# A change to a kernel

A Trainium2 kernel in Tile. Each change is traced through the code before it is run; then its result is given, and at the end why.

## The inputs

From the reference program:

~~~python
D_MODEL = 1024
BATCH = 1
SEQ = 512
DEPTH = 2
MIX_WIDTH = 2 * D_MODEL
N_GROUPS = 4
GROUP_WIDTH = MIX_WIDTH // N_GROUPS
N_IN_SPLITS = 10
IN_WIDTH = N_IN_SPLITS * GROUP_WIDTH
EPS = 1e-6
S5_CH = 16
S5_GROUPS = GROUP_WIDTH // S5_CH
S5_STATE = 64
S5_DT_MIN = 1e-3
S5_DT_MAX = 1e-1
DA_HEADS = 4
DA_HEAD_DIM = GROUP_WIDTH // DA_HEADS // 2
DA_V_DIM = 2 * DA_HEAD_DIM
ROPE_THETA = 500000.0
ROPE_DIMS = DA_HEAD_DIM // 4
Q_BLOCK = 128
LRU_BLOCKS = 8
LRU_BLOCK_DIM = GROUP_WIDTH // LRU_BLOCKS
LRU_C = 8.0
CONV_WIDTH = 4
MEM_TOKENS = 256
MEM_HEADS = 4
MEM_HEAD_DIM = GROUP_WIDTH // MEM_HEADS
kernel_name = "hymba_s5_diffattn_rglru_memory"
F32 = jnp.float32
~~~

The reference program's inputs, by name, type and shape:

~~~text
x: float32 [1, 512, 1024]
mem: float32 [1, 256, 1024]
positions: int32 [1, 512]
norm_g: float32 [2, 1024]
w_in: float32 [2, 1024, 5120]
w_out: float32 [2, 2048, 1024]
s5_lambda_re: float32 [2, 32, 64]
s5_lambda_im: float32 [2, 32, 64]
s5_log_dt: float32 [2, 32]
s5_b_re: float32 [2, 32, 64, 16]
s5_b_im: float32 [2, 32, 64, 16]
s5_c_re: float32 [2, 32, 16, 64]
s5_c_im: float32 [2, 32, 16, 64]
s5_d: float32 [2, 32, 16]
s5_w_glu: float32 [2, 512, 1024]
da_lambda_q1: float32 [2, 64]
da_lambda_k1: float32 [2, 64]
da_lambda_q2: float32 [2, 64]
da_lambda_k2: float32 [2, 64]
da_subln_g: float32 [2, 128]
lru_conv_w: float32 [2, 4, 512]
lru_conv_b: float32 [2, 512]
lru_w_a: float32 [2, 8, 64, 64]
lru_b_a: float32 [2, 512]
lru_w_x: float32 [2, 8, 64, 64]
lru_b_x: float32 [2, 512]
lru_lambda: float32 [2, 512]
mem_norm_g: float32 [2, 1024]
w_mem_kv: float32 [2, 1024, 1024]
final_norm_g: float32 [1024]
~~~

## The kernel

This version passes the check below. Parts that the changes do not touch are left out, as marked.

~~~python
import math
from contextlib import ExitStack
import numpy as np
import concourse.bass as bass
import concourse.tile as tile
from concourse import mybir
from concourse._compat import with_exitstack
F32 = mybir.dt.float32
F32R = mybir.dt.float32r
BF16 = mybir.dt.bfloat16
I32 = mybir.dt.int32
AF = mybir.ActivationFunctionType
ALU = mybir.AluOpType
AX = mybir.AxisListType
P = 128
D = 1024
L = 512
NT = L // P
DEPTH = 2
GW = 512
EPS = 1e-6
MEMT = 256
T = 4
NC = L // T
ROPE_THETA = 500000.0
ORDER = ["q v k kv cx au cg bg mq ag mg gl oAM0 oAM1 oBC0 oBC1".split(),
         "q k cx v kv au mq bg mg ag cg gl oAM0 oAM1 oBC0 oBC1".split()]
C_ID, C_DM, C_IF, C_KEEP, C_CM, C_END = 0, 128, 144, 152, 152, 280
def shape_constants():
    c = np.zeros((P, C_END), np.float32)
    c[:, C_ID:C_ID + 128] = np.eye(P)
    dm = np.zeros((2, T, 16, 16), np.float32)
    dm[:, 0] = np.eye(16)
    c[:, C_DM:C_DM + 16] = dm.reshape(P, 16)
    q, k = np.arange(P)[:, None], np.arange(P)[None, :]
    c[:, C_CM:C_CM + 128] = np.where(k > q, np.float32(-1e30), np.float32(0))
    c[:, C_IF:C_IF + 8] = (np.float32(ROPE_THETA)
                           ** (-np.arange(0, 16, 2, dtype=np.float32) / np.float32(16)))[None]
    return c
MEM_AHEAD = 2
BD_AHEAD = 3
S5P_AT = 2
D_MEM = (3, 2, 1)
D_S5 = (1, 1, 2, 2, 1, 2)
D_AT = 2
class Streams:
    def __init__(self):
        self.now = 0
        self.hook = lambda: None
        self.live = {}
    def start(self, name, gen):
        self.live[name] = [gen, self.now]
    def step(self, name):
        s = self.live[name]
        try:
            d = next(s[0])
            s[1] = self.now + (1 if d is None else d)
        except StopIteration:
            del self.live[name]
    def tick(self):
        self.now += 1
        self.hook()
        for name in list(self.live):
            if name in self.live and self.live[name][1] <= self.now:
                self.step(name)
    def join(self, *names):
        while any(n in self.live for n in names):
            self.tick()
@with_exitstack
def tile_kernel(ctx: ExitStack, tc: tile.TileContext, A, out):
    nc = tc.nc
    V, S, G, PE = nc.vector, nc.scalar, nc.gpsimd, nc.tensor
    const = ctx.enter_context(tc.tile_pool(name="const", bufs=1))
    wpool = ctx.enter_context(tc.tile_pool(name="wpool", bufs=2))
    big = ctx.enter_context(tc.tile_pool(name="big", bufs=14))
    mid = ctx.enter_context(tc.tile_pool(name="mid", bufs=4))
    sm2 = ctx.enter_context(tc.tile_pool(name="sm2", bufs=10))
    tiny = ctx.enter_context(tc.tile_pool(name="tiny", bufs=2))
    ps = ctx.enter_context(tc.tile_pool(name="ps", bufs=1, space=bass.MemoryType.PSUM))
    uid = [0]
    def nm(s):
        uid[0] += 1
        return f"{s}_{uid[0]}"
    def b8(shape, name, dtype=F32):
        return big.tile(shape, dtype, tag="b8", name=nm(name))
    def b4(shape, name, dtype=F32):
        return mid.tile(shape, dtype, tag="b4", name=nm(name))
    def b2(shape, name, dtype=F32):
        return sm2.tile(shape, dtype, tag="b2", name=nm(name))
    def ti(n, name):
        return tiny.tile([P, n], F32, tag=name, name=nm(name))
    def acc(shape=(P, 512)):
        return ps.tile(list(shape), F32, tag="acc", bufs=4, name=nm("acc"))
    def sc2(shape):
        return ps.tile(list(shape), F32, tag="sc", bufs=1, name=nm("sc"))
    def tp(shape=(P, 4, 128)):
        return ps.tile(list(shape), F32, tag="tp", bufs=2, name=nm("tp"))
    def ms(shape):
        return ps.tile(list(shape), F32, tag="tp", bufs=2, name=nm("ms"))
# ... lines 100 to 104 left out
    NRAW, NHI, NLO = 2, 3, 3
    def w_dma(upto):
        while loaded[0] < min(upto, len(pieces)):
            w_load(loaded[0])
            loaded[0] += 1
    def w_load(i):
        src = pieces[i]
        raw = wpool.tile([P, 1024], F32, tag="raw", bufs=NRAW, name=nm("raw"))
        if len(src.shape) == 3:
            nc.sync.dma_start(out=raw.rearrange("p (a b) -> p a b", a=src.shape[1]), in_=src)
        else:
            dst = raw.rearrange("p (a b c) -> p a b c", a=src.shape[1], b=src.shape[2])
            for j in range(src.shape[2]):
                nc.sync.dma_start(out=dst[:, :, j], in_=src[:, :, j])
        wbuf[i] = raw
    def w_split(i, pool_):
        while split[pool_] < min(i + 1, len(pieces)):
            j = split[pool_]
            split[pool_] += 1
            if pool_ == "hi":
                hi = wpool.tile([P, 1024], F32R, tag="whi", bufs=NHI, name=nm("whi"))
                S.copy(hi, wbuf[j])
                wbuf[j] = (wbuf[j], hi)
            else:
                w_split(j, "hi")
                raw, hi = wbuf[j]
                lo = wpool.tile([P, 1024], F32R, tag="wlo", bufs=NLO, name=nm("wlo"))
# ... lines 132 to 134 left out
    def w_use(i):
        w_split(i + NHI - 1, "hi")
        w_split(i + NLO - 1, "lo")
        return wbuf.pop(i)
    xr = A["x"].rearrange("o (t p) d -> p (o t) d", p=P)
    xd = ctx.enter_context(tc.tile_pool(name="xd", bufs=1, space=bass.MemoryType.DRAM)).tile([L, D], F32, tag="xd", name="xd")
    xdr = xd.rearrange("(t p) d -> p t d", p=P)
    xt = {}
    def new_x():
        xt[0] = b8([P, 2, D], "x")
        xt[1] = b8([P, 2, D], "x")
    def xs(t):
        return xt[t // 2][:, t % 2, :]
    new_x()
    cst = const.tile([P, C_KEEP], F32, tag="cst", name="cst")
# ... lines 150 to 152 left out
    def kview(w):
        return w.rearrange("(k p) c -> p k c", p=P)
    w_in, w_out = A["w_in"], A["w_out"]
    plan = []
    COL = {n: i * GW for i, n in enumerate(["au", "ag", "q", "k", "v", "bg", "cx", "cg", "mq", "mg"])}
    def add(l, n, u, ps_):
        plan.append((l, n, u, list(range(len(pieces), len(pieces) + len(ps_)))))
        pieces.extend(ps_)
    def cm_pieces(w, c0):
        v = kview(w[:, c0:c0 + 256])
        return [v[:, 0:4], v[:, 4:8]]
    def tm_pieces(w, c0):
        v = kview(w[:, c0:c0 + 512])
        return [v[:, 2 * i:2 * i + 2] for i in range(v.shape[1] // 2)]
    for l in range(DEPTH):
        for n in ORDER[l]:
            if n == "kv":
                for u in range(2):
                    add(l, "mk", u, cm_pieces(A["w_mem_kv"][l], 256 * u))
                add(l, "mv", 0, tm_pieces(A["w_mem_kv"][l], 512))
            elif n == "gl":
                w = A["s5_w_glu"][l].rearrange("(k p) (s c) -> p k s c", p=P, s=2)
                for u in range(2):
                    add(l, "gl", u, [w[:, 2 * i:2 * i + 2, :, 256 * u:256 * u + 256] for i in range(2)])
            elif n[0] == "o":
                ps_ = []
                for g in n[1:3]:
                    r0 = 512 * "ABCM".index(g)
                    ps_ += tm_pieces(w_out[l, r0:r0 + 512], 512 * int(n[3]))
                add(l, "o", n[1:], ps_)
            elif n in ("q", "k", "v", "au"):
                add(l, n, 0, tm_pieces(w_in[l], COL[n]))
            else:
                for u in range(2):
                    add(l, n, u, cm_pieces(w_in[l], COL[n] + 256 * u))
    eps_t = const.tile([P, 1], F32, tag="eps", name="eps")
    V.memset(eps_t, EPS)
    sq0 = ti(1, "sq0")
    S.activation(sq0, eps_t, AF.Sqrt)
    posi = const.tile([P, NT], I32, tag="posi", name="posi")
    nc.sync.dma_start(out=xs(0), in_=xr[:, 0, :])
    S.dma_start(out=grow, in_=A["norm_g"][0:1, :])
    ident = cst[:, C_ID:C_ID + 128]
    nc.sync.dma_start(out=cst[:, C_ID:C_KEEP], in_=A["consts"][:, C_ID:C_KEEP])
    for t in range(1, NT):
# ... lines 198 to 200 left out
    for half in range(2):
        PE.matmul(gnp[:, half], one, grow[:, 512 * half:512 * half + 512], start=True, stop=True)
    gnb = gnp.rearrange("p a b -> p (a b)")
    nc.sync.dma_start(out=posi, in_=A["positions"].rearrange("o (t p) -> p (o t)", p=P))
# ... lines 205 to 220 left out
    for i, n in enumerate(["da_lambda_q1", "da_lambda_k1", "da_lambda_q2", "da_lambda_k2"]):
        nc.sync.dma_start(out=dal[:, i], in_=A[n].partition_broadcast(P))
    def rstd_of(src, width, junk):
        ss = ti(1, "ss")
        S.activation(junk, src, AF.Square, accum_out=ss)
        sd = ti(1, "sd")
        S.activation(sd, ss, AF.Sqrt, scale=1.0 / width, bias=eps_t)
        r = ti(1, "rstd")
        V.reciprocal(r, sd)
        return r
    def norm_h(t):
        h = b4([P, D], "h")
        r = rstd_of(xs(t), D, h)
        scale_h(h, t, r)
        return h
    def scale_h(h, t, r):
        for half in range(2):
            c = slice(512 * half, 512 * half + 512)
            V.scalar_tensor_tensor(out=h[:, c], in0=xs(t)[:, c], scalar=r, in1=cur["gnb"][:, c], op0=ALU.mult, op1=ALU.mult)
    lastins = {}
    def transpose_split(h, hi, lo, c0):
        for half in range(2):
            pt = tp()
            for k in range(4):
                kk = half * 4 + k
                lastins["pe"] = PE.transpose(pt[:, k, :], h[:, kk * 128:(kk + 1) * 128], ident)
            dh = hi[half][:, :, c0:c0 + 128]
            lastins["act"] = S.copy(dh, pt)
            lastins["dve"] = V.tensor_tensor(out=lo[half][:, :, c0:c0 + 128], in0=pt, in1=dh, op=ALU.subtract)
    cur = {"gnb": gnb}
    def new_hT():
        cur["hi"] = [b8([P, 4, L], "hThi", F32R), b8([P, 4, L], "hThi", F32R)]
        cur["lo"] = [b8([P, 4, L], "hTlo", F32R), b8([P, 4, L], "hTlo", F32R)]
# ... lines 254 to 266 left out
    pv = const.tile([P, DEPTH, 81], F32, tag="pv", name="pv")
    S.copy(pv, pvp)
    lre, lim = pv[:, :, 0:16], pv[:, :, 16:32]
    def c32(name, n=16):
        return const.tile([P, DEPTH, n], F32, tag=name, name=name)
    def tt(o, a, b, op):
        V.tensor_tensor(out=o, in0=a, in1=b, op=op)
# ... lines 274 to 279 left out
    dsum = const.tile([P, 2, DEPTH], F32, tag="dsum", name="dsum")
# ... lines 281 to 288 left out
    S.activation(e4, e4, AF.Exp, scale=-1.0)
    ang = b2([P, 64], "ang")
    posf = const.tile([P, NT], F32, tag="posf", name="posf")
# ... lines 292 to 296 left out
    MAGIC = 12582912.0
# ... lines 298 to 311 left out
    sn = const.tile([P, 64], F32, tag="sn", name="sn")
    cs = const.tile([P, 64], F32, tag="cs", name="cs")
    S.activation(sn, ang, AF.Sin)
    S.activation(cs, ang, AF.Sin, scale=0.5)
# ... lines 316 to 321 left out
    apr = const.tile([P, DEPTH, 16, 5], F32, tag="apr", name="apr")
    api = const.tile([P, DEPTH, 16, 5], F32, tag="api", name="api")
# ... lines 324 to 327 left out
    apr2 = const.tile([P, 32, 4], F32, tag="apr2", name="apr2")
    api2 = const.tile([P, 32, 4], F32, tag="api2", name="api2")
    nlam = const.tile([P, DEPTH], F32, tag="nlam", name="nlam")
    sbg = const.tile([P, DEPTH], F32, tag="sbg", name="sbg")
    hb = c32("hb", 8)
    def params():
# ... lines 334 to 337 left out
        def cmul(o, a, b):
            tt(tA, apr[:, :, :, a], apr[:, :, :, b], ALU.mult)
            tt(tB, api[:, :, :, a], api[:, :, :, b], ALU.mult)
            tt(apr[:, :, :, o], tA, tB, ALU.subtract)
            tt(tA, apr[:, :, :, a], api[:, :, :, b], ALU.mult)
            tt(tB, api[:, :, :, a], apr[:, :, :, b], ALU.mult)
            tt(api[:, :, :, o], tA, tB, ALU.add)
# ... lines 345 to 352 left out
        def dbl(co, so, ci, si):
            tt(tA, si, si, ALU.mult)
            V.scalar_tensor_tensor(out=tB, in0=si, scalar=2.0, in1=ci, op0=ALU.mult, op1=ALU.mult)
            V.tensor_scalar(out=co, in0=tA, scalar1=-2.0, scalar2=1.0, op0=ALU.mult, op1=ALU.add)
            V.tensor_copy(so, tB)
# ... lines 358 to 364 left out
        V.reciprocal(rden, rden)
        V.tensor_scalar(out=nr, in0=apr[:, :, :, 1], scalar1=1.0, scalar2=None, op0=ALU.subtract)
        tt(tA, nr, lre, ALU.mult)
        tt(tB, ni, lim, ALU.mult)
# ... lines 369 to 371 left out
        tt(tB, nr, lim, ALU.mult)
        tt(tA, tA, tB, ALU.subtract)
        tt(f_im, tA, rden, ALU.mult)
        yield
        yield
        tt(nlam, dsum[:, 1, :], dsum[:, 0, :], ALU.subtract)
        LAM_INIT = [0.8 - 0.6 * math.exp(-0.3 * l) for l in range(DEPTH)]
        for l in range(DEPTH):
            V.tensor_scalar(out=nlam[:, l:l + 1], in0=nlam[:, l:l + 1], scalar1=-LAM_INIT[l], scalar2=None, op0=ALU.add)
        for l in range(DEPTH):
            V.tensor_scalar(out=sbg[:, l:l + 1], in0=pv[:, l, 32:33], scalar1=0.5 * (1.0 - LAM_INIT[l]), scalar2=None, op0=ALU.mult)
        V.tensor_scalar(out=z4, in0=e4, scalar1=2.0, scalar2=None, op0=ALU.add)
        V.reciprocal(z4, z4)
        tt(z4, z4, e4, ALU.mult)
        tt(zz, z4, z4, ALU.mult)
        V.tensor_scalar(out=pl, in0=zz, scalar1=2.0 / 17, scalar2=2.0 / 15, op0=ALU.mult, op1=ALU.add)
        for n in (13, 11, 9, 7, 5, 3, 1):
            if n in (11, 5):
                yield
            tt(pl, pl, zz, ALU.mult)
            V.tensor_scalar(out=pl, in0=pl, scalar1=2.0 / n, scalar2=None, op0=ALU.add)
        tt(pl, pl, z4, ALU.mult)
        V.tensor_scalar(out=cpos, in0=llam, scalar1=-1.0, scalar2=0.0, op0=ALU.mult, op1=ALU.max)
        tt(cpos, cpos, pl, ALU.add)
        V.tensor_scalar(out=hb, in0=pv[:, :, 53:61], scalar1=0.5, scalar2=None, op0=ALU.mult)
        V.tensor_scalar(out=cneg, in0=cpos, scalar1=-4.0, scalar2=None, op0=ALU.mult)
        V.tensor_scalar(out=cpos, in0=cpos, scalar1=4.0, scalar2=None, op0=ALU.mult)
    idb = const.tile([P, P], BF16, tag="idb", name="idb")
    cmb = const.tile([P, P], BF16, tag="cmb", name="cmb")
    V.tensor_copy(idb, ident)
    V.tensor_copy(cmb, cmk)
    nsum = const.tile([P, NT], F32, tag="nsum", name="nsum")
    mrs = const.tile([P, 2], F32, tag="mrs", name="mrs")
    WT = [const.tile([P, 4, 2, 64], F32, tag=f"WT{i}", name=f"WT{i}") for i in range(2)]
    VV = [const.tile([P, 4, 2, T, 16], F32, tag=f"VV{i}", name=f"VV{i}") for i in range(2)]
    MT = const.tile([P, 2, T, 4, 16], F32, tag="MT", name="MT")
    for t_ in WT + VV + [MT]:
        G.memset(t_, 0.0)
    late.close()
    def cm_block(rhs, nk, evac, ids, ncol=L):
        hi, lo = rhs
        a = [acc(), acc()]
        nh = nk // 2
        for hf, pid in enumerate(ids):
            whi, wlo = (w.rearrange("p (k c) -> p k c", k=nh) for w in w_use(pid))
            for j in range(2):
                c = slice(j * 128, (j + 1) * 128)
                i = 0
                for kk in range(nh):
                    k = hf * nh + kk
                    for w, h in ((whi, hi), (whi, lo), (wlo, hi)):
                        PE.matmul(a[j][:, :ncol], w[:, kk, c], h(k), start=(hf == 0 and i == 0),
                                  stop=(hf == 1 and i == 3 * nh - 1))
                        i += 1
                if hf == 1:
                    evac(j, a[j])
                yield
    def tm_block(lhs, evac, ids, tiles=NT, late=False):
        hi, lo = lhs
        a = [acc() for _ in range(tiles)]
        np_ = len(ids)
        wv = {}
        def mm(p, t):
            whi, wlo = wv[p]
            for kk in range(2):
                k = 2 * p + kk
                for i, (h, w) in enumerate(((hi, whi), (hi, wlo), (lo, whi))):
                    PE.matmul(a[t], h(k, t), w[:, kk, :], start=(p == 0 and kk == 0 and i == 0),
                              stop=(p == np_ - 1 and kk == 1 and i == 2))
            if p == np_ - 1:
                evac(t, a[t])
        def take(p):
            wv[p] = [w.rearrange("p (k c) -> p k c", k=2) for w in w_use(ids[p])]
        for p in range(np_ - 2 if late else np_):
            take(p)
            for t in range(tiles):
                mm(p, t)
                if t % 2 == 1:
                    yield
        if late:
            take(np_ - 2)
            take(np_ - 1)
            for t in range(tiles):
                mm(np_ - 2, t)
                mm(np_ - 1, t)
                yield
    def h_cm():
        hi, lo = cur["hi"], cur["lo"]
        return (lambda k: hi[k // 4][:, k % 4, :]), (lambda k: lo[k // 4][:, k % 4, :])
    def h_tm():
        hi, lo = cur["hi"], cur["lo"]
        return ((lambda k, t: hi[k // 4][:, k % 4, t * 128:(t + 1) * 128]),
                (lambda k, t: lo[k // 4][:, k % 4, t * 128:(t + 1) * 128]))
    def h_au():
        hi = [a.rearrange("p k (c s) -> p k s c", s=T) for a in cur["hi"]]
        lo = [a.rearrange("p k (c s) -> p k s c", s=T) for a in cur["lo"]]
        return ((lambda k, t: hi[k // 4][:, k % 4, t, :]), (lambda k, t: lo[k // 4][:, k % 4, t, :]))
    def qk_evac(dst):
        def f(t, a):
            z = b2([P, 8, 64], "qz")
            S.copy(z, a.rearrange("p (m d) -> p m d", d=64))
            z12 = z[:, :, 0:16].rearrange("p m (s f) -> p m s f", f=8)
            ca = rcos[:, t, :].unsqueeze(1).unsqueeze(1).to_broadcast([P, 8, 2, 8])
            sa = rsin[:, t, :].unsqueeze(1).unsqueeze(1).to_broadcast([P, 8, 2, 8])
            rab = b2([P, 2, 8, 2, 8], "rab")
            ra, rb = rab[:, 0], rab[:, 1]
            tt(ra, z12, ca, ALU.mult)
            tt(rb, z12, sa, ALU.mult)
            tt(z12[:, :, 0, :], ra[:, :, 0, :], rb[:, :, 1, :], ALU.subtract)
            tt(z12[:, :, 1, :], ra[:, :, 1, :], rb[:, :, 0, :], ALU.add)
            pend.append((dst, t, z, st.now))
        return f
    pend = []
    def flush_qk():
        while pend and st.now - pend[0][3] >= 2:
            dst, t, z, _ = pend.pop(0)
            pt = tp()
            for j in range(4):
                PE.transpose(pt[:, j, :], z[:, 2 * j:2 * j + 2, :].rearrange("p m d -> p (m d)"), ident)
            ts = slice(t * 128, (t + 1) * 128)
            if len(dst) == 1:
                S.copy(dst[0][:, :, ts], pt)
            else:
                for m in range(2):
                    own, oth = slice(m * 64, m * 64 + 64), slice(64 - m * 64, 128 - m * 64)
                    S.copy(dst[m][own, :, ts], pt[own])
                    tt(dst[m][oth, :, ts], pt[own], dst[m][own, :, ts], ALU.subtract)
    st.hook = flush_qk
    def attention(l, R):
# ... lines 501 to 505 left out
        oss = const.tile([P, 16], F32, tag="oss", name=nm("oss"))
# ... lines 507 to 509 left out
        live = {}
        qs_ = {}
        def q_parts(i):
            qi = qT[:, :, i * 128:(i + 1) * 128]
            qh = b4([P, 2, 4, 128], "qh", F32R)
            ql = b4([P, 2, 4, 128], "ql", F32R)
            for m in range(2):
                own, oth = slice(m * 64, m * 64 + 64), slice(64 - m * 64, 128 - m * 64)
                S.copy(qh[own, m], qi[own])
                S.copy(qh[oth, m], qi[own])
                tt(ql[own, m], qi[own], qh[own, m], ALU.subtract)
                tt(ql[oth, m], qi[own], qh[own, m], ALU.subtract)
            qs_[i] = (qh, ql)
        def scores(n):
            i, h = items[n]
            N = (i + 1) * 128
            M = max(N, 256)
# ... lines 527 to 550 left out
        def ptrans(n):
            i, h = items[n]
            e, rc, _ = live[n]
            pt = tp()
            for j in range(i + 1):
                PE.transpose(pt[:, j, :], e[:, 0, j * 128:(j + 1) * 128], ident)
            pT = b2([P, 4, 128], "pT")
            S.copy(pT[:, :i + 1, :], pt[:, :i + 1, :])
            live[n] = (None, rc, pT)
        def av(n):
            i, h = items[n]
            _, rc, pT = live.pop(n)
            a = ms((P, 128))
            for j in range(i + 1):
                PE.matmul(a, pT[:, j, :], v[:, j, h * 128:(h + 1) * 128], start=(j == 0), stop=(j == i))
            S.activation(o[:, h, i * 128:(i + 1) * 128], a, AF.Copy, scale=rc[:, 0:1])
            jk = b2([P, 128], "jk")
            S.activation(jk, a, AF.Square, scale=rc[:, 0:1], accum_out=oss[:, i * 4 + h:i * 4 + h + 1])
# ... lines 569 to 576 left out
    def attention_fin(l, R):
        o, oss, gate = R["o"], R["oss"], R["bg"]
        sd = const.tile([P, 16], F32, tag="osd", name=nm("osd"))
        S.activation(sd, oss, AF.Sqrt, scale=1.0 / 128, bias=eps_t)
        rs = const.tile([P, 16], F32, tag="ors", name=nm("ors"))
# ... lines 582 to 592 left out
    def gate_evac(g, u):
        def f(j, a):
            th = b2([P, L], "th")
            S.activation(th, a, AF.Tanh, scale=0.5)
            V.scalar_tensor_tensor(out=g[:, 2 * u + j, :], in0=th, scalar=1.0, in1=a, op0=ALU.add, op1=ALU.mult)
        return f
    def lru(l, R):
        while "par" in st.live:
            yield
        bd = R["bd"]
        xc = R["xc"]
        r_ = b8([P, 4, L], "lr")
        i_ = b8([P, 4, L], "li")
        for c in range(4):
            xh = b2([P, L], "xh", F32R)
            xl = b2([P, L], "xl", F32R)
            S.copy(xh, xc[:, c, :])
            tt(xl, xc[:, c, :], xh, ALU.subtract)
            for w, dst in enumerate((r_, i_)):
                p_ = tp((P, L))
                bh, bl = bd[w]
                PE.matmul(p_, bh[:, c, :], xh, start=True, stop=False)
                PE.matmul(p_, bh[:, c, :], xl, start=False, stop=False)
                PE.matmul(p_, bl[:, c, :], xh, start=False, stop=True)
                S.activation(dst[:, c, :], p_, AF.Tanh, scale=0.5, bias=hb[:, l, 4 * w + c:4 * w + c + 1])
            yield
        for c in range(4):
            V.scalar_tensor_tensor(out=xc[:, c, :], in0=i_[:, c, :], scalar=1.0, in1=xc[:, c, :], op0=ALU.add, op1=ALU.mult)
            S.activation(i_[:, c, :], r_[:, c, :], AF.Tanh, scale=cpos[:, l, c:c + 1], bias=cpos[:, l, c:c + 1])
        yield
        for c in range(4):
            S.activation(r_[:, c, :], r_[:, c, :], AF.Exp, scale=cneg[:, l, c:c + 1], bias=cneg[:, l, c:c + 1])
            a2 = b2([P, L], "a2")
            S.activation(a2, r_[:, c, :], AF.Square)
            V.scalar_tensor_tensor(out=i_[:, c, :], in0=a2, scalar=1.0, in1=i_[:, c, :], op0=ALU.add, op1=ALU.mult)
            yield
        S.activation(i_.rearrange("p c t -> p (c t)"), i_.rearrange("p c t -> p (c t)"), AF.Sqrt)
        yield
        for c in range(4):
            tt(xc[:, c, :], xc[:, c, :], i_[:, c, :], ALU.mult)
            V.tensor_tensor_scan(out=i_[:, c, :], data0=r_[:, c, :], data1=xc[:, c, :], initial=0.0, op0=ALU.mult, op1=ALU.add)
            yield
        R["yc"] = i_
    def gated(y, g, scale, c):
        V.scalar_tensor_tensor(out=g[:, c, :], in0=y[:, c, :], scalar=scale, in1=g[:, c, :], op0=ALU.mult, op1=ALU.mult)
    def mem_prep(l, R):
        mt = [b4([P, D], "mt"), b4([P, D], "mt")]
        for t in range(2):
            nc.sync.dma_start(out=mt[t], in_=A["mem"].rearrange("o (t p) d -> p (o t) d", p=P)[:, t, :])
        mg = b4([P, D], "mg")
        S.dma_start(out=mg, in_=A["mem_norm_g"][l, :].partition_broadcast(P))
        R["mt"], R["mgb"] = mt, mg
    def mem_norm(l, R):
# ... lines 646 to 661 left out
        R["mhi"], R["mlo"] = mhi, mlo
    def split_evac(hi, lo, a):
        S.copy(hi, a)
        tt(lo, a, hi, ALU.subtract)
    def mem_attention(l, R):
# ... lines 667 to 671 left out
        for h in range(4):
            s = sc2((P, NT, MEMT))
            for t in range(NT):
                ts = slice(t * 128, (t + 1) * 128)
                for i, (q, k) in enumerate(((qmh, kmh), (qmh, kml), (qml, kmh))):
                    PE.matmul(s[:, t, :], q[:, h, ts], k[:, h, :], start=(i == 0), stop=(i == 2))
            mx = ti(4, "mmx")
            V.tensor_reduce(out=mx, in_=s, op=ALU.max, axis=AX.X)
            nmx = ti(4, "mnx")
            V.tensor_scalar(out=nmx, in0=mx, scalar1=-scale, scalar2=None, op0=ALU.mult)
            e = b4([P, NT, MEMT], "me")
            sm = ti(4, "msm")
            for t in range(NT):
                S.activation(e[:, t, :], s[:, t, :], AF.Exp, bias=nmx[:, t:t + 1], scale=scale, accum_out=sm[:, t:t + 1])
            rc = ti(4, "mrc")
            V.reciprocal(rc, sm)
            for t in range(NT):
                S.activation(e[:, t, :], e[:, t, :], AF.Copy, scale=rc[:, t:t + 1])
            yield D_MEM[0]
            pT = b8([P, 2, 2, L], "mpT", F32R)
            for mb in range(2):
                pt = tp()
                for t in range(NT):
                    PE.transpose(pt[:, t, :], e[:, t, mb * 128:(mb + 1) * 128], ident)
                split_evac(pT[:, 0, mb], pT[:, 1, mb], pt.rearrange("p t q -> p (t q)"))
            yield D_MEM[1]
            y = tp((P, L))
            i = 0
            for mb in range(2):
                for v_, j in ((vmh, 0), (vmh, 1), (vml, 0)):
                    PE.matmul(y, v_[:, mb, h * 128:(h + 1) * 128], pT[:, j, mb, :], start=(i == 0), stop=(i == 5))
                    i += 1
            V.scalar_tensor_tensor(out=gate[:, h, :], in0=y, scalar=0.5, in1=gate[:, h, :], op0=ALU.mult, op1=ALU.mult)
            yield D_MEM[2]
    def s5_load(l, R):
        B = [b2([P, 32, 16], "B") for _ in range(2)]
        Cw = b2([P, 4, 2, 64], "Cw")
        for i, n in enumerate(("s5_b_re", "s5_b_im")):
            src = A[n][l].rearrange("g p h -> p g h")
            nc.sync.dma_start(out=B[0][i * 64:(i + 1) * 64], in_=src)
            nc.sync.dma_start(out=B[1][64 - i * 64:128 - i * 64], in_=src)
        for i, n in enumerate(("s5_c_re", "s5_c_im")):
            nc.sync.dma_start(out=Cw[:, :, i], in_=A[n][l].rearrange("(b g) h p -> (g h) b p", b=4))
        R["B"], R["Cw"] = B, Cw
    bbx = const.tile([P, 32, 16], F32, tag="bbx", name="bbx")
    cs_ = const.tile([P, 32, 16], F32, tag="cs_", name="cs_")
    cc_ = const.tile([P, 2, 16, 16], F32, tag="cc_", name="cc_")
    tab0 = const.tile([P, 2, 16, 16], F32, tag="tab0", name="tab0")
    tab1 = const.tile([P, 2, 16, 8], F32, tag="tab1", name="tab1")
    def bc(ap, axis, shape):
        return ap.unsqueeze(axis).to_broadcast(shape)
    def s5_params(l, R):
        while "par" in st.live:
            yield
        B, Cw = R["B"], R["Cw"]
        f2 = b2([P, 2, 32], "f2")
        f2_re, f2_im = f2[:, 0], f2[:, 1]
        for dst, src in ((apr2, apr), (api2, api), (f2_re, f_re), (f2_im, f_im)):
            for half in range(2):
                for g in range(2):
                    oh, ih = slice(half * 64, (half + 1) * 64), slice(g * 64, (g + 1) * 64)
                    if len(src.shape) == 4:
                        S.copy(dst[oh].rearrange("p (q g) d -> p q g d", g=2)[:, :, g], src[ih, l, :, 0:4])
                    else:
                        S.copy(dst[oh].rearrange("p (q g) -> p q g", g=2)[:, :, g], src[ih, l])
            yield
        t1 = b2([P, 32, 16], "t1")
        t2 = b2([P, 32, 16], "t2")
        fr = bc(f2_re, 2, [P, 32, 16])
        fi = bc(f2_im, 2, [P, 32, 16])
        V.tensor_scalar(out=B[1][0:64], in0=B[1][0:64], scalar1=-1.0, scalar2=None, op0=ALU.mult)
        tt(t1, B[0], fr, ALU.mult)
        tt(t2, B[1], fi, ALU.mult)
        yield
        tt(bbx, t1, t2, ALU.add)
        yield
        pc = tp((P, 4, 128))
        for b in range(4):
            PE.transpose(pc[:, b], Cw[:, b].rearrange("p i c -> p (i c)"), ident)
        for i in range(2):
            hs = slice(i * 64, (i + 1) * 64)
            S.activation(cs_[hs].rearrange("p (b g) h -> p b (g h)", b=4), pc[hs], AF.Copy, scale=1.0 if i == 0 else -1.0)
        for i in range(2):
            for g in range(2):
                S.copy(cc_[g * 64:(g + 1) * 64, i], cs_[i * 64:(i + 1) * 64].rearrange("p (q g) h -> p q g h", g=2)[:, :, g])
        yield
        cn, sn_ = ph_c[:, l, :], ph_s[:, l, :]
        for tab, size in ((tab0, 16), (tab1, 8)):
# ... lines 760 to 762 left out
            while n < size:
                cb, sb = bc(cn, 2, [P, 16, n]), bc(sn_, 2, [P, 16, n])
                u1, u2 = t1[:, 0:16, :n], t2[:, 0:16, :n]
                tt(u1, tab[:, 0, :, 0:n], cb, ALU.mult)
                tt(u2, tab[:, 1, :, 0:n], sb, ALU.mult)
                tt(tab[:, 0, :, n:2 * n], u1, u2, ALU.subtract)
                tt(u1, tab[:, 1, :, 0:n], cb, ALU.mult)
                tt(u2, tab[:, 0, :, 0:n], sb, ALU.mult)
                tt(tab[:, 1, :, n:2 * n], u1, u2, ALU.add)
                n *= 2
                c2, s2, q2 = ti(16, "cn"), ti(16, "sn"), ti(16, "q2")
                tt(q2, sn_, sn_, ALU.mult)
                V.scalar_tensor_tensor(out=s2, in0=sn_, scalar=2.0, in1=cn, op0=ALU.mult, op1=ALU.mult)
                V.tensor_scalar(out=c2, in0=q2, scalar1=-2.0, scalar2=1.0, op0=ALU.mult, op1=ALU.add)
                cn, sn_ = c2, s2
                yield
    def au_evac(au):
        def f(s, a):
            S.copy(au[:, :, :, T - 1 - s, :].rearrange("p q g h -> p (q g) h"), a.rearrange("p (a h) -> p a h", h=16))
        return f
    def s5(l, R):
        au = R["au"]
        U = b8([P, 16, NC], "U")
        for f in range(4):
            pt = tp()
            for j in range(4):
                q = 4 * f + j
                PE.transpose(pt[:, j, :], au[:, q].rearrange("p g r h -> p (g r h)"), ident)
            S.copy(U[:, 4 * f:4 * f + 4, :], pt)
            yield
        yg = b8([P, T, 16, 2, 16], "yg")
        xp = [b2([P, 4, NC], f"xp{i}") for i in range(2)]
        for i in range(2):
            V.memset(xp[i][:, :, 0], 0.0)
        def w_rows(f):
            sh = [P, 8, T, 16]
            gs8 = slice(8 * f, 8 * f + 8)
            t1 = b2(sh, "wt1")
            t2 = b2(sh, "wt2")
            tt(t1, bc(apr2[:, gs8], 3, sh), bc(bbx[:, gs8], 2, sh), ALU.mult)
            bby = tiny.tile([P, 8, 16], F32, tag="bby", bufs=1, name=nm("bby"))
            for i in range(2):
                hs, ot = slice(i * 64, i * 64 + 64), slice(64 - i * 64, 128 - i * 64)
                S.activation(bby[hs], bbx[ot, gs8], AF.Copy, scale=-1.0 if i == 0 else 1.0)
            tt(t2, bc(api2[:, gs8], 3, sh), bc(bby, 2, sh), ALU.mult)
            tt(t1, t1, t2, ALU.add)
            return t1.rearrange("p (q g) d h -> p q (g d h)", g=2)
        def w_turn(f, wd):
            pt = tp()
            for j in range(4):
                PE.transpose(pt[:, j, :], wd[:, j], ident)
            pk = ms((P, 4, 2, 16))
            for j in range(4):
                PE.matmul(pk[:, j].rearrange("p g h -> p (g h)"), wd[:, j],
                          cs_[:, 8 * f + 2 * j:8 * f + 2 * j + 2, :].rearrange("p g h -> p (g h)"), start=True, stop=True)
            for i in range(2):
                for g in range(2):
                    hs = slice(g * 64, (g + 1) * 64)
                    S.copy(WT[i][hs, :, g, :], pt[hs, :, i * 64:(i + 1) * 64])
            kq = tiny.tile([P, 4, 16], F32, tag="kq", bufs=1, name=nm("kq"))
            tt(kq, bc(pv[:, l, 65 + 4 * f:69 + 4 * f], 2, [P, 4, 16]), bc(cst[:, C_DM:C_DM + 16], 1, [P, 4, 16]), ALU.mult)
            for g in range(2):
                hs = slice(g * 64, (g + 1) * 64)
                tt(kq[hs], pk[hs, :, g], kq[hs], ALU.add)
            return kq
        def kernel_rows(kq):
            for t in range(T):
                n = 16 * (t + 1)
                for g in range(2):
                    G.dma_start(out=MT[g * 64 + 64 - n:g * 64 + 64, g, t], in_=kq[g * 64:g * 64 + n])
        def c_weights(f):
            qs = slice(4 * f, 4 * f + 4)
            sh = [P, 4, T, 16]
            t1 = b2(sh, "wt1")
            t2 = b2(sh, "wt2")
            a_r = bc(apr[:, l, qs, 1:5], 3, sh)
            a_i = bc(api[:, l, qs, 1:5], 3, sh)
            c_r = bc(cc_[:, 0, qs], 2, sh)
            c_i = bc(cc_[:, 1, qs], 2, sh)
            for dst, x1, x2, op in ((VV[0], a_r, a_i, ALU.add), (VV[1], a_i, a_r, ALU.subtract)):
                tt(t1, x1, c_r, ALU.mult)
                tt(t2, x2, c_i, ALU.mult)
                for g in range(2):
                    hs = slice(g * 64, (g + 1) * 64)
                    tt(dst[hs, :, g], t1[hs], t2[hs], op)
        def states(f):
            B = sc2((P, 2, 4, NC))
            for j in range(4):
                for i in range(2):
                    PE.matmul(B[:, i, j, :], WT[i][:, j].rearrange("p g c -> p (g c)"), U[:, 4 * f + j, :], start=True, stop=True)
            return B
        def outputs(f):
            y = tp()
            for j in range(4):
                PE.matmul(y[:, j, :], U[:, 4 * f + j, :], MT[:, :, :, j, :], start=True, stop=False)
                for i in range(2):
                    PE.matmul(y[:, j, :], xp[i][:, j, :], VV[i][:, j].rearrange("p g t h -> p (g t h)"),
                              start=False, stop=(i == 1))
            S.copy(yg[:, :, 4 * f:4 * f + 4].rearrange("p t q g h -> p t (q g) h"),
                   y.rearrange("p q (g t h) -> p t (q g) h", g=2, t=T))
        def turned(f, B):
            qs = slice(4 * f, 4 * f + 4)
            u = b2([P, 4, NC], "u")
            tcq = b2([P, 4, NC], "tcq")
            tsq = b2([P, 4, NC], "tsq")
            s4 = [P, 4, 8, 16]
            v4 = [a.rearrange("p q (a b) -> p q a b", b=16) for a in (u, tcq, tsq)]
            f0 = [bc(tab0[:, i, qs], 2, s4) for i in range(2)]
            f1 = [bc(tab1[:, i, qs], 3, s4) for i in range(2)]
            tt(v4[1], f0[0], f1[0], ALU.mult)
            tt(v4[0], f0[1], f1[1], ALU.mult)
            tt(tcq, tcq, u, ALU.subtract)
            tt(v4[2], f0[1], f1[0], ALU.mult)
            tt(v4[0], f0[0], f1[1], ALU.mult)
            tt(tsq, tsq, u, ALU.add)
            xr_ = [b2([P, 4, NC], f"xr{i}") for i in range(2)]
            tt(xr_[0], B[:, 0], tcq, ALU.mult)
            tt(u, B[:, 1], tsq, ALU.mult)
            tt(xr_[0], xr_[0], u, ALU.add)
            tt(xr_[1], B[:, 1], tcq, ALU.mult)
            tt(u, B[:, 0], tsq, ALU.mult)
            tt(xr_[1], xr_[1], u, ALU.subtract)
            return xr_, u, tcq, tsq
        def scans(f, xr_):
            for j in range(4):
                dec = mag4[:, l, 4 * f + j:4 * f + j + 1].to_broadcast([P, NC])
                for i in range(2):
                    V.tensor_tensor_scan(out=xr_[i][:, j, :], data0=dec, data1=xr_[i][:, j, :], initial=0.0,
                                         op0=ALU.mult, op1=ALU.add)
        def turned_back(xr_, u, tcq, tsq):
            m = NC - 1
            tcm, tsm, v = tcq[:, :, :m], tsq[:, :, :m], u[:, :, :m]
            xm = [a[:, :, :m] for a in xr_]
            xo = [a[:, :, 1:] for a in xp]
            tt(xo[0], xm[0], tcm, ALU.mult)
            tt(v, xm[1], tsm, ALU.mult)
            tt(xo[0], xo[0], v, ALU.subtract)
            tt(xo[1], xm[0], tsm, ALU.mult)
            tt(v, xm[1], tcm, ALU.mult)
            V.scalar_tensor_tensor(out=xo[1], in0=xo[1], scalar=-1.0, in1=v, op0=ALU.mult, op1=ALU.subtract)
        wd = w_rows(0)
        yield D_S5[0]
        kq = w_turn(0, wd)
        yield D_S5[1]
        for f in range(4):
            B = states(f)
            if f:
                outputs(f - 1)
            kernel_rows(kq)
            x_ = turned(f, B)
            yield D_S5[2]
            scans(f, x_[0])
            if f < 3:
                wd = w_rows(f + 1)
                turned_back(*x_)
                yield D_S5[3]
                c_weights(f)
            else:
                c_weights(f)
                turned_back(*x_)
                yield D_S5[3]
            yield D_S5[4]
            if f < 3:
                kq = w_turn(f + 1, wd)
                yield D_S5[5]
        outputs(3)
        yield
        yhi = b8([P, 4, L], "yhi", F32R)
        ylo = b8([P, 4, L], "ylo", F32R)
        ygf = yg.rearrange("p t q g h -> p t (q g h)")
        for c in range(4):
            pt = tp()
            for t in range(T):
                PE.transpose(pt[:, t, :], ygf[:, t, c * 128:(c + 1) * 128], ident)
            yf = b2([P, NC, T], "yf")
            S.activation(yf.rearrange("p c t -> p t c"), pt, AF.Gelu_apprx_tanh)
            yff = yf.rearrange("p c t -> p (c t)")
            S.copy(yhi[:, c, :], yff)
            tt(ylo[:, c, :], yff, yhi[:, c, :], ALU.subtract)
            if c == 3:
                S.activation(ti(1, "sq0"), yff[:, 0:1], AF.Exp)
            yield
        R["yhi"], R["ylo"] = yhi, ylo
    def split_mixed(m, R, key):
        hi = b8([P, 4, L], "mxh", F32R)
        lo = b8([P, 4, L], "mxl", F32R)
        R[key] = (hi, lo)
        for c in range(4):
            S.copy(hi[:, c, :], m[:, c, :])
            tt(lo[:, c, :], m[:, c, :], hi[:, c, :], ALU.subtract)
            yield
    def run(gen):
        for _ in gen:
            st.tick()
    Rl = [dict() for _ in range(DEPTH)]
    def run_split(g, R):
        for _ in split_mixed(R[{"A": "ag", "B": "bg", "C": "cg", "M": "mg"}[g]], R, g):
            pass
    def lru_load(l, R):
# ... lines 962 to 964 left out
        for w, n in enumerate(("lru_w_a", "lru_w_x")):
            src = A[n][l].rearrange("(c b) i j -> b i c j", b=2)
            for b in range(2):
                G.dma_start(out=bd[w][b * 64:(b + 1) * 64, :, b * 64:(b + 1) * 64], in_=src[b])
        R["bd"] = []
        for w in range(2):
            bh = b2([P, 4, 128], "bh", F32R)
            bl = b2([P, 4, 128], "bl", F32R)
            S.copy(bh, bd[w])
            tt(bl, bd[w], bh, ALU.subtract)
            R["bd"].append((bh, bl))
    def glu_evac(R):
        def f(j, a):
            R["glu"].append(a)
        return f
    def s5p_start(l):
        s5_load(l, Rl[l])
        st.start("s5p", s5_params(l, Rl[l]))
    st.start("par", params())
    s5p_start(0)
    for pi, (l, n, u, ids) in enumerate(plan):
        R = Rl[l]
        if any(p[0] == l and p[1] == "mk" for p in plan[pi:pi + MEM_AHEAD]) and "memn" not in R:
            R["memn"] = True
            if l == 0:
                mem_prep(l, R)
# ... lines 991 to 993 left out
        if n in ("q", "k"):
            R[n + "T"] = [b8([P, 4, L], "qT")] if n == "q" else [b8([P, 4, L], "kT", F32R) for _ in range(2)]
            run(tm_block(h_tm(), qk_evac(R[n + "T"]), ids))
        elif n == "v":
            vt = R["v"] = b8([P, NT, 512], "v")
            def v_evac(t, a, vt=vt):
                S.copy(vt[:, t, :], a)
            run(tm_block(h_tm(), v_evac, ids))
        elif n == "cx":
            if u == 0:
                R["xc"] = b8([P, 4, L], "xc")
            xct = R["xc"]
            def cx_evac(j, a, u=u, xct=xct, l=l):
                c = 2 * u + j
                cx = b2([P, L], "cx")
                S.copy(cx, a)
                def tap(i):
                    return pv[:, l, 33 + 4 * i + c:34 + 4 * i + c]
                S.activation(xct[:, c, :], a, AF.Identity, scale=tap(3), bias=pv[:, l, 49 + c:50 + c])
                for i in range(3):
                    V.scalar_tensor_tensor(out=xct[:, c, 3 - i:], in0=cx[:, :L - 3 + i], scalar=tap(i), in1=xct[:, c, 3 - i:],
                                           op0=ALU.mult, op1=ALU.add)
            run(cm_block(h_cm(), 8, cx_evac, ids))
            if u == 1:
                st.start("lru", lru(l, R))
        elif n == "au":
            R["au"] = b8([P, 16, 2, T, 16], "au")
            run(tm_block(h_au(), au_evac(R["au"]), ids))
            def s5_all(l=l, R=R):
                while "s5p" in st.live:
                    yield
                yield from s5(l, R)
            st.start("s5", s5_all())
        elif n in ("ag", "bg", "cg", "mg"):
            if u == 0:
                R[n] = b8([P, 4, L], n)
            run(cm_block(h_cm(), 8, gate_evac(R[n], u), ids))
            if u == 1:
                if n == "cg":
                    def cfin(l=l, R=R):
                        while "lru" in st.live:
                            yield
                        for c in range(4):
                            gated(R["yc"], R["cg"], 0.25, c)
                            yield
                    st.start("cfin", cfin())
                elif n == "mg":
                    st.start("mem", mem_attention(l, R))
                elif n == "bg":
                    def bfin(l=l, R=R):
                        while "attn" in st.live:
                            yield
                        yield from attention_fin(l, R)
                    st.start("bfin", bfin())
        elif n == "mk":
            if u == 0:
                st.join("memn")
                R["kv"] = [b8([P, 2048], "kv", F32R) for _ in range(2)]
            kvt = R["kv"]
            mhi, mlo = R["mhi"], R["mlo"]
            def mk_evac(j, a, u=u, kvt=kvt):
                split_evac(*(x[:, (2 * u + j) * 256:(2 * u + j + 1) * 256] for x in kvt), a[:, :256])
            run(cm_block(((lambda k, m=mhi: m[:, k, :]), (lambda k, m=mlo: m[:, k, :])), 8, mk_evac, ids, ncol=MEMT))
        elif n == "mv":
            kvt = R["kv"]
            mhi, mlo = R["mhi"], R["mlo"]
            def mv_evac(t, a, kvt=kvt):
                split_evac(*(x[:, 1024 + t * 512:1024 + (t + 1) * 512] for x in kvt), a)
            run(tm_block(((lambda k, t, m=mhi: m[:, k, t * 128:(t + 1) * 128]),
                          (lambda k, t, m=mlo: m[:, k, t * 128:(t + 1) * 128])), mv_evac, ids, tiles=2))
        elif n == "mq":
            if u == 0:
                R["qm"] = [b8([P, 4, L], "qm", F32R) for _ in range(2)]
            qmt = R["qm"]
            def mq_evac(j, a, u=u, qmt=qmt):
                split_evac(*(x[:, 2 * u + j, :] for x in qmt), a)
# ... lines 1070 to 1096 left out
        if n == "o":
# ... lines 1098 to 1113 left out
                def nextsplit(R=R, gs=ORDER[l][-2][1:3]):
                    for g in gs:
                        while any(w in st.live for w in waits[g]):
                            yield
                        yield from split_mixed(R[tile_of[g]], R, g)
# ... lines 1119 to 1133 left out
            hs = {}
            def o_evac(t, a, half=half, last=last, l=l, hs=hs):
                x_ = [xs(t)[:, 0:512], xs(t)[:, 512:1024]]
                xc_ = x_[half]
# ... lines 1138 to 1167 left out
_INS = ["x", "mem", "positions", "norm_g", "w_in", "w_out",
# ... lines 1169 to 1172 left out
def kernel(**inputs):
# ... lines 1174 to 1177 left out
    for name in _INS:
        a = np.ascontiguousarray(inputs[name])
        arrays[f"in_{name}_dram"] = a
        aps[name] = nc.dram_tensor(f"in_{name}_dram", a.shape, mybir.dt.from_np(a.dtype), kind="ExternalInput").ap()
    c = shape_constants()
    arrays["in_consts_dram"] = c
    aps["consts"] = nc.dram_tensor("in_consts_dram", c.shape, F32, kind="ExternalInput").ap()
    o = nc.dram_tensor("out_0_dram", (1, L, D), F32, kind="ExternalOutput").ap()
# ... lines 1186 to 1190 left out
~~~

## The check

Each version is built for the chip and then run in the instruction-level simulator with its race detector on. The run must end, and the outputs must be finite and agree with the reference within bounds. A version can fail by a data race, a semaphore race, a deadlock, NaN or inf, wrong values, a read of memory that it has not written, or a refusal by the build. The simulator fills memory that was never written with NaN and refuses most reads of bytes that still belong to an earlier tile. Tile gives a tile its slot at its first write; tiles of one tag take their slots in the order in which the code first writes them, while other ready work may be reordered; a deadlock over slots is found when the kernel is built.

## Change 1, to the kernel above

~~~diff
--- before.py
+++ after.py
@@ -42,6 +42,7 @@
 S5P_AT = 2
 D_MEM = (3, 2, 1)
 D_S5 = (1, 1, 2, 2, 1, 2)
+D_U = 4
 D_AT = 2
 class Streams:
     def __init__(self):
@@ -180,7 +181,7 @@
                     r0 = 512 * "ABCM".index(g)
                     ps_ += tm_pieces(w_out[l, r0:r0 + 512], 512 * int(n[3]))
                 add(l, "o", n[1:], ps_)
-            elif n in ("q", "k", "v", "au"):
+            elif n in ("q", "k", "v"):
                 add(l, n, 0, tm_pieces(w_in[l], COL[n]))
             else:
                 for u in range(2):
@@ -403,8 +404,8 @@
     nsum = const.tile([P, NT], F32, tag="nsum", name="nsum")
     mrs = const.tile([P, 2], F32, tag="mrs", name="mrs")
     WT = [const.tile([P, 4, 2, 64], F32, tag=f"WT{i}", name=f"WT{i}") for i in range(2)]
-    VV = [const.tile([P, 4, 2, T, 16], F32, tag=f"VV{i}", name=f"VV{i}") for i in range(2)]
-    MT = const.tile([P, 2, T, 4, 16], F32, tag="MT", name="MT")
+    VV = [const.tile([P, 4, T, 2, 16], F32, tag=f"VV{i}", name=f"VV{i}") for i in range(2)]
+    MT = const.tile([P, 4, T, 2, 16], F32, tag="MT", name="MT")
     for t_ in WT + VV + [MT]:
         G.memset(t_, 0.0)
     late.close()
@@ -462,10 +463,6 @@
         hi, lo = cur["hi"], cur["lo"]
         return ((lambda k, t: hi[k // 4][:, k % 4, t * 128:(t + 1) * 128]),
                 (lambda k, t: lo[k // 4][:, k % 4, t * 128:(t + 1) * 128]))
-    def h_au():
-        hi = [a.rearrange("p k (c s) -> p k s c", s=T) for a in cur["hi"]]
-        lo = [a.rearrange("p k (c s) -> p k s c", s=T) for a in cur["lo"]]
-        return ((lambda k, t: hi[k // 4][:, k % 4, t, :]), (lambda k, t: lo[k // 4][:, k % 4, t, :]))
     def qk_evac(dst):
         def f(t, a):
             z = b2([P, 8, 64], "qz")
@@ -713,6 +710,7 @@
         for i, n in enumerate(("s5_c_re", "s5_c_im")):
             nc.sync.dma_start(out=Cw[:, :, i], in_=A[n][l].rearrange("(b g) h p -> (g h) b p", b=4))
         R["B"], R["Cw"] = B, Cw
+    s5dram = ctx.enter_context(tc.tile_pool(name="s5dram", bufs=2, space=bass.MemoryType.DRAM))
     bbx = const.tile([P, 32, 16], F32, tag="bbx", name="bbx")
     cs_ = const.tile([P, 32, 16], F32, tag="cs_", name="cs_")
     cc_ = const.tile([P, 2, 16, 16], F32, tag="cc_", name="cc_")
@@ -776,21 +774,22 @@
                 V.tensor_scalar(out=c2, in0=q2, scalar1=-2.0, scalar2=1.0, op0=ALU.mult, op1=ALU.add)
                 cn, sn_ = c2, s2
                 yield
-    def au_evac(au):
-        def f(s, a):
-            S.copy(au[:, :, :, T - 1 - s, :].rearrange("p q g h -> p (q g) h"), a.rearrange("p (a h) -> p a h", h=16))
+    def au_evac(R, u):
+        def f(j, a):
+            c = 2 * u + j
+            ac = R["au"][:, c]
+            S.copy(ac, a.rearrange("p (c r) -> p r c", r=T))
+            G.dma_start(out=R["aud"][c * P:(c + 1) * P], in_=ac)
         return f
     def s5(l, R):
-        au = R["au"]
         U = b8([P, 16, NC], "U")
-        for f in range(4):
-            pt = tp()
-            for j in range(4):
-                q = 4 * f + j
-                PE.transpose(pt[:, j, :], au[:, q].rearrange("p g r h -> p (g r h)"), ident)
-            S.copy(U[:, 4 * f:4 * f + 4, :], pt)
-            yield
-        yg = b8([P, T, 16, 2, 16], "yg")
+        src = R["aud"].rearrange("(q g h) s c -> g s h q c", q=16, g=2)
+        for g in range(2):
+            for r in range(T):
+                k = g * 64 + r * 16
+                G.dma_start(out=U[k:k + 16], in_=src[g, T - 1 - r])
+        yf = b8([P, 4, NC, T], "yf")
+        yield D_U
         xp = [b2([P, 4, NC], f"xp{i}") for i in range(2)]
         for i in range(2):
             V.memset(xp[i][:, :, 0], 0.0)
@@ -829,7 +828,7 @@
             for t in range(T):
                 n = 16 * (t + 1)
                 for g in range(2):
-                    G.dma_start(out=MT[g * 64 + 64 - n:g * 64 + 64, g, t], in_=kq[g * 64:g * 64 + n])
+                    G.dma_start(out=MT[g * 64 + 64 - n:g * 64 + 64, :, t, g], in_=kq[g * 64:g * 64 + n])
         def c_weights(f):
             qs = slice(4 * f, 4 * f + 4)
             sh = [P, 4, T, 16]
@@ -844,7 +843,7 @@
                 tt(t2, x2, c_i, ALU.mult)
                 for g in range(2):
                     hs = slice(g * 64, (g + 1) * 64)
-                    tt(dst[hs, :, g], t1[hs], t2[hs], op)
+                    tt(dst[hs, :, :, g], t1[hs], t2[hs], op)
         def states(f):
             B = sc2((P, 2, 4, NC))
             for j in range(4):
@@ -854,12 +853,22 @@
         def outputs(f):
             y = tp()
             for j in range(4):
-                PE.matmul(y[:, j, :], U[:, 4 * f + j, :], MT[:, :, :, j, :], start=True, stop=False)
+                PE.matmul(y[:, j, :], MT[:, j].rearrange("p t g h -> p (t g h)"), U[:, 4 * f + j, :], start=True, stop=False)
                 for i in range(2):
-                    PE.matmul(y[:, j, :], xp[i][:, j, :], VV[i][:, j].rearrange("p g t h -> p (g t h)"),
+                    PE.matmul(y[:, j, :], VV[i][:, j].rearrange("p t g h -> p (t g h)"), xp[i][:, j, :],
                               start=False, stop=(i == 1))
-            S.copy(yg[:, :, 4 * f:4 * f + 4].rearrange("p t q g h -> p t (q g) h"),
-                   y.rearrange("p q (g t h) -> p t (q g) h", g=2, t=T))
+            ys = b2([P, 4, NC], "ys")
+            S.copy(ys, y)
+            yd = s5dram.tile([4, 32, T, NC], F32, tag="yd", name=nm("yd"))
+            for t in range(T):
+                G.dma_start(out=yd[:, :, t].rearrange("j k c -> k j c"), in_=ys[32 * t:32 * t + 32])
+            yl = b2([P, T, NC], "yl")
+            G.dma_start(out=yl, in_=yd.rearrange("j k t c -> (j k) t c"))
+            return yl
+        def gelu(f, yl):
+            S.activation(yf[:, f].rearrange("p c t -> p t c"), yl, AF.Gelu_apprx_tanh)
+            if f == 3:
+                S.activation(ti(1, "sq0"), yf[:, f, 0, 0:1], AF.Exp)
         def turned(f, B):
             qs = slice(4 * f, 4 * f + 4)
             u = b2([P, 4, NC], "u")
@@ -904,10 +913,11 @@
         yield D_S5[0]
         kq = w_turn(0, wd)
         yield D_S5[1]
+        yl = None
         for f in range(4):
             B = states(f)
             if f:
-                outputs(f - 1)
+                yl = outputs(f - 1)
             kernel_rows(kq)
             x_ = turned(f, B)
             yield D_S5[2]
@@ -921,26 +931,22 @@
                 c_weights(f)
                 turned_back(*x_)
                 yield D_S5[3]
+            if f:
+                gelu(f - 1, yl)
             yield D_S5[4]
             if f < 3:
                 kq = w_turn(f + 1, wd)
                 yield D_S5[5]
-        outputs(3)
-        yield
+        yl = outputs(3)
         yhi = b8([P, 4, L], "yhi", F32R)
         ylo = b8([P, 4, L], "ylo", F32R)
-        ygf = yg.rearrange("p t q g h -> p t (q g h)")
-        for c in range(4):
-            pt = tp()
-            for t in range(T):
-                PE.transpose(pt[:, t, :], ygf[:, t, c * 128:(c + 1) * 128], ident)
-            yf = b2([P, NC, T], "yf")
-            S.activation(yf.rearrange("p c t -> p t c"), pt, AF.Gelu_apprx_tanh)
-            yff = yf.rearrange("p c t -> p (c t)")
-            S.copy(yhi[:, c, :], yff)
-            tt(ylo[:, c, :], yff, yhi[:, c, :], ALU.subtract)
-            if c == 3:
-                S.activation(ti(1, "sq0"), yff[:, 0:1], AF.Exp)
+        for f in range(4):
+            if f == 3:
+                yield
+                gelu(3, yl)
+            yff = yf[:, f].rearrange("p c t -> p (c t)")
+            S.copy(yhi[:, f, :], yff)
+            tt(ylo[:, f, :], yff, yhi[:, f, :], ALU.subtract)
             yield
         R["yhi"], R["ylo"] = yhi, ylo
     def split_mixed(m, R, key):
@@ -1017,8 +1023,12 @@
             if u == 1:
                 st.start("lru", lru(l, R))
         elif n == "au":
-            R["au"] = b8([P, 16, 2, T, 16], "au")
-            run(tm_block(h_au(), au_evac(R["au"]), ids))
+            if u == 0:
+                R["au"] = b8([P, 4, T, NC], "au")
+                R["aud"] = s5dram.tile([GW, T, NC], F32, tag="aud", name=nm("aud"))
+            run(cm_block(h_cm(), 8, au_evac(R, u), ids))
+            if u == 0:
+                continue
             def s5_all(l=l, R=R):
                 while "s5p" in st.live:
                     yield
~~~

### Trace

1. The hunks in order.
   - `D_U = 4` is a new delay.
   - `au` leaves the `tm_pieces` list and gets two plan entries of `cm_pieces`.
   - `VV` and `MT` become `[P,4,T,2,16]`.
   - `h_au` is removed.
   - DRAM pool `s5dram` (bufs=2) is added, with tags `aud` and `yd`.
   - `au_evac` copies from PSUM, then stores to `aud`.
   - `U` is loaded by eight DMAs; tag b8 holds `yf` in place of `yg`.
   - `kernel_rows` and `c_weights` get new indices.
   - `outputs` swaps matmul operands, bounces through `yd` and returns `yl`; tag b2 gains `ys` and `yl`.
   - `gelu` is new, and the loop and tail of `s5` change.
   - The `au` branch runs twice, with `continue` at u=0.

2. Weight pieces. Before: `tm_pieces` of 512 columns gave 4 pieces of `[P,2,512]`. Now each u gives `[v[:, 0:4], v[:, 4:8]]`, 2 pieces of `[P,4,256]`, 1024 floats each, 4 in all. Ids stay consecutive, and `cm_block` calls `w_use(pid)` in that order. Ticks: 4 pieces by 2 yields was 8; now 2 units by 2 by 2 is 8. The lookaheads concern `mk` and, by its name, the lru weights. The extra entry lies after both `kv` and `cx` in both orders, so it cannot shift either within its layer. `continue` skips the rest of the body for u=0; part of that is left out (1070 to 1096).

3. Projection. `cm_block` gives `a[j]` as channels by 512 tokens, with j=0,1 and c = 2u+j in 0..3. It starts its bank once (`hf == 0 and i == 0`), and the three products hi·hi, hi·lo and lo·hi are those of the old block. `a.rearrange("p (c r) -> p r c", r=T)` is `[128,4,128]`, matching `R["au"][:, c]`. ScalarE may read PSUM at this stride; the Trainium skill on PSUM makes a stride slow for matmuls, not illegal. Rows c*128 to c*128+127 of `aud` are written, and c=0..3 covers all 512.

4. Does `U` hold the old order? Before, partition was g*64 + r*16 + h, with r = T-1-s. Now `"(q g h) s c -> g s h q c"` has h = 512/32 = 16. `src[g, T - 1 - r]` is `[16,16,128]`, going to `U[k:k+16]` with k = g*64+16r. First trip g=0,r=0: partitions 0..15 get s=3. Middle g=0,r=3: 48..63 get s=0. Last g=1,r=3: 112..127 get s=0. All 128 partitions are written and the mapping is equal. Only dim 0 steps partitions, dtypes are equal (no cast), and the last run is 512 B contiguous. Each DMA has 256 runs, far from a descriptor problem.

5. Is the DRAM read ordered after the stores? The Trainium skill on DMA engines says two DMAs on one queue are not ordered, only a completion wait is. `aud` is a pool tile, so its accesses are traced and the eight loads depend on the four stores by semaphore. `xd` is another such pool tile. The accesses are plain views of that tile, with no handle made outside the pool. Closed by `R["aud"] = s5dram.tile(...)`, called before either `run`.

6. Weights of `outputs`. `MT[:, j]` flattened is 128 columns (t,g,h), contiguous. `kernel_rows` writes `MT[..., :, t, g]` as `[n,4,16]` from `kq[g*64:g*64+n]`, `[n,4,16]`. For t=0, n=16: rows g*64+48..63; for t=3, n=64: all of the half. This is the old placement with axes moved. Entries of the other g remain zero from the memset. `dst[hs, :, :, g]` is `[64,4,T,16]`, equal to `t1[hs]`. `w_turn` does not touch these tiles. `outputs(f-1)` still precedes `kernel_rows` and `c_weights(f)`, so the contents are those of the right f.

7. Matmuls. lhsT is `MT[:, j]` (K=128, M=128), rhs is `U[:, 4f+j, :]` (N=128), and out is `y[:, j, :]`, rows (t,g,h), columns c. Contraction remains over U's partitions; the state terms swap alike. Each j opens with start=True and finishes before the next j, on other columns of the bank. Clearing bits for j+1 leaves finished data intact. Both operands are fp32.

8. The bounce. `ys[32t:32t+32]` is `[32,4,128]` and `yd[:, :, t]` permuted to k,j,c is `[32,4,128]`. t=0 takes rows 0..31, t=3 takes 96..127. The load `"(j k) t c"` gives partition 32j+16g+h, and channel f*128+32j+16g+h is (4f+j)*32+16g+h, the old (q g h) order. `yd` is fully written by four stores before the load. `gelu` writes `yf[:, f]` viewed p,t,c, so token 4c+t is right.

9. Does each `yl` survive and match its f? At f=1, `yl = outputs(0)` then `gelu(0, yl)`; f=3 gives outputs(2), gelu(2); the tail gives outputs(3), gelu(3). The tail's f=0..2 copies read slices 0..2, already written. At f=3 `gelu(3, yl)` precedes `yff`. Nothing unwritten is read.

10. Can tag b2 (10 slots) lock? At `w_rows(f+1)` live are xp0, xp1, yl, u, tcq, tsq, xr0, xr1, wt1 and wt2: exactly 10, where the old peak was 9. Another stream's tile, such as attention's `pT`, would make 11. Must that hold forever? `turned_back` writes only the existing `xp` and u, so u, tcq, tsq and both xr can be released without wt2. `yl` needs only its DMA and a `yf` slot. `pT` is released by the `av` matmuls. Ready work may pass a blocked first write, so no cycle appears in the printed lines. `scores` is partly left out, so some doubt remains.

11. Tag b8 (14 slots). `au` is now released by its stores and no longer by PE transposes. `yf` replaces `yg` one for one, first written later in the same f=1 trip. `yhi` and `ylo` come one tick earlier than before, but after the matmuls that end `U`. The release of `yf` then needs `yl`, already requested before `yhi`, and the `yhi` and `ylo` slots. A blocked later gate does not stop it.
   The full b8 total cannot be formed from the printed lines.

12. Space and ticks. SBUF tile sizes are unchanged: `VV` and `MT` keep their element counts and the new pool is in DRAM. Yields: the old four for U become one of 4, and the tail keeps five. `s5` thus ends on the same tick, so the next `s5p` start is not moved against readers of `apr2`, `cs_` and the tables.

13. Weighing. Every index map agrees with the old one, and each DRAM round trip goes through a tracked tile. The riskiest new access is the load of `yl` from `yd` after four stores on the same queue, closed by `yd = s5dram.tile(...)`, which makes the load wait on all four. The remaining doubt is slot pressure on b2 and b8, possible but without a cycle found. The forecast is that the check passes.

Verdict before the run: it passes the check (chance of passing: 82 in 100).

### Result

The version passed the check. It also gave the right result on a Trainium2 chip.

## Why change 1 passed

A near version deadlocked:

~~~text
DeadlockException: Deadlock detected!
Tile acc_1335_7022 (needed by I-7030, InstMatmult from kernel.py::425) is waiting for a slot of tag 'acc' of pool 'ps' (bufs=4); all of that tag's slots are held by acc_1289_6730, acc_1290_6731, acc_1312_6876, acc_1313_6877.
Tile mg_1288_6729 (needed by I-6822, InstTensorScalarPtr from kernel.py::595) is waiting for a slot of tag 'b8' of pool 'big' (bufs=14); all of that tag's slots are held by U_1155_6074, bg_1219_6372, hThi_782_4278, hThi_783_4279, hTlo_784_4280, hTlo_785_4281, kv_975_5343, kv_976_5344, li_940_5128, qm_1137_6019, qm_1138_6020, yg_1156_6083, yhi_1157_6084, ylo_1158_6085.
[cut]
~~~

From that version to this one (the hunks that bear on the fault; one other is left out):

~~~diff
--- before.py
+++ after.py
@@ -790,7 +789,5 @@
                 k = g * 64 + r * 16
                 G.dma_start(out=U[k:k + 16], in_=src[g, T - 1 - r])
-        yg = b8([P, 4, 4, NC], "yg")
-        yhi = b8([P, 4, L], "yhi", F32R)
-        ylo = b8([P, 4, L], "ylo", F32R)
+        yf = b8([P, 4, NC, T], "yf")
         yield D_U
         xp = [b2([P, 4, NC], f"xp{i}") for i in range(2)]
@@ -861,19 +858,16 @@
                     PE.matmul(y[:, j, :], VV[i][:, j].rearrange("p t g h -> p (t g h)"), xp[i][:, j, :],
                               start=False, stop=(i == 1))
-            S.copy(yg[:, f], y)
+            ys = b2([P, 4, NC], "ys")
+            S.copy(ys, y)
             yd = s5dram.tile([4, 32, T, NC], F32, tag="yd", name=nm("yd"))
             for t in range(T):
-                G.dma_start(out=yd[:, :, t].rearrange("j k c -> k j c"), in_=yg[32 * t:32 * t + 32, f])
+                G.dma_start(out=yd[:, :, t].rearrange("j k c -> k j c"), in_=ys[32 * t:32 * t + 32])
             yl = b2([P, T, NC], "yl")
             G.dma_start(out=yl, in_=yd.rearrange("j k t c -> (j k) t c"))
             return yl
         def gelu(f, yl):
-            yf = b2([P, NC, T], "yf")
-            S.activation(yf.rearrange("p c t -> p t c"), yl, AF.Gelu_apprx_tanh)
-            yff = yf.rearrange("p c t -> p (c t)")
-            S.copy(yhi[:, f, :], yff)
-            tt(ylo[:, f, :], yff, yhi[:, f, :], ALU.subtract)
+            S.activation(yf[:, f].rearrange("p c t -> p t c"), yl, AF.Gelu_apprx_tanh)
             if f == 3:
-                S.activation(ti(1, "sq0"), yff[:, 0:1], AF.Exp)
+                S.activation(ti(1, "sq0"), yf[:, f, 0, 0:1], AF.Exp)
         def turned(f, B):
             qs = slice(4 * f, 4 * f + 4)
@@ -945,7 +939,14 @@
                 yield D_S5[5]
         yl = outputs(3)
-        yield D_YL
-        gelu(3, yl)
-        yield
+        yhi = b8([P, 4, L], "yhi", F32R)
+        ylo = b8([P, 4, L], "ylo", F32R)
+        for f in range(4):
+            if f == 3:
+                yield
+                gelu(3, yl)
+            yff = yf[:, f].rearrange("p c t -> p (c t)")
+            S.copy(yhi[:, f, :], yff)
+            tt(ylo[:, f, :], yff, yhi[:, f, :], ALU.subtract)
+            yield
         R["yhi"], R["ylo"] = yhi, ylo
     def split_mixed(m, R, key):
~~~

The easiest break was over the 14 slots of tag `b8`. A tile takes its slot at its first write (the check's stated rule). In the near version `gelu(0)` already wrote `yhi` and `ylo`, so from trip f=1 `U`, `yg`, `yhi` and `ylo` were held together.

Its message lists 14 holders: those four plus `bg`, four `hT` tiles, two `kv`, `li` and two `qm`. `mg_1288_6729` then found no slot. Four `acc` tiles were held as well, so `acc_1335_7022` waited. Likely the held `acc` tiles include the gate blocks whose evacuation writes `mg`. What kept the `s5` tiles from being released is in the cut part.

The passing version gathers the gelu output in one tile, `yf = b8([P, 4, NC, T], "yf")`. It bounces `y` through the `b2` tile `ys`, and calls `yhi = b8(...)` and `ylo = b8(...)` only after `yl = outputs(3)`, the last reader of `U`. During the trips `s5` therefore holds `U` and `yf`, as the original held `U` and `yg`, two tiles fewer than the near version.

Data order holds too: `aud` and `yd` are pool tiles, so Tile orders their loads after their stores. The Trainium skill's page on DMA says a shared queue alone would not.

The trace in hindsight. The forecast was right. Step 11 decided it: `yf` replaces `yg` one for one, and `yhi` and `ylo` come after `U`'s last matmuls. 

Step 11's closing claim, "A blocked later gate does not stop it", rested on reasoning without a formed `b8` total. The near version shows that a blocked `mg` can be part of a deadlock. Step 13 ranked the `yl` load as riskiest, whereas the near run points to the `b8` lifetimes.

The result settles the slot doubts on `b2` (10 live at `w_rows(f+1)`) and on `b8`, and the index maps of steps 4, 6 and 8. Step 2's lookahead touches left-out lines.

To carry over. When a change moves per-chunk work into a loop of an interleaved stream, compare, per tag, which tiles are first written before the stream's big input is released. Two outputs written a few trips earlier can take the slots another stream's gate tile needs.
